# A change to a kernel

A Trainium2 kernel in Tile for eight cores. Each change is traced through the code before it is run; then its result is given, and at the end why.

## The inputs

From the reference program:

~~~python
D_MODEL = 2048
BATCH = 1
SEQ = 512
DEPTH = 1
FOX_HEAD_DIM = 128
FOX_WIDTH = D_MODEL // 2
FOX_HEADS = FOX_WIDTH // FOX_HEAD_DIM
RWKV_HEAD_DIM = 64
RWKV_WIDTH = D_MODEL // 2
RWKV_HEADS = RWKV_WIDTH // RWKV_HEAD_DIM
DECAY_LORA = max(32, int(round(D_MODEL ** 0.5 * 1.8 / 32)) * 32)
AAA_LORA = max(32, int(round(D_MODEL ** 0.5 * 1.8 / 32)) * 32)
Q_BLOCK = 128
RMS_EPS = 1e-6
GN_EPS = 64e-5
L2_EPS = 1e-12
FOX_SIZES = (FOX_WIDTH, FOX_WIDTH, FOX_WIDTH, FOX_WIDTH, FOX_HEADS)
RWKV_SIZES = (RWKV_WIDTH, RWKV_WIDTH, RWKV_WIDTH, RWKV_WIDTH, DECAY_LORA, AAA_LORA)
FOX_COLS = sum(FOX_SIZES)
RWKV_COLS = sum(RWKV_SIZES)
IN_COLS = FOX_COLS + RWKV_COLS + 2 * D_MODEL
kernel_name = "fox_rwkv7_gated_parallel_hybrid"
_drawn_inputs = setup_float32
def setup_float32(seed: int = 0) -> dict:
    key = jax.random.key(0)
    ks = jax.random.split(key, 20)
    n = jax.random.normal
    L, D = DEPTH, D_MODEL
    return {
        "x": n(ks[0], (BATCH, SEQ, D), jnp.float32),
        "norm_gain": 1.0 + 0.05 * n(ks[1], (L, D), jnp.float32),
        "w_in": n(ks[2], (L, D, IN_COLS), jnp.float32) * D ** -0.5,
        "fox_forget_bias": 3.0 + 0.5 * n(ks[3], (L, FOX_HEADS), jnp.float32),
        "rwkv_shift_mix": jax.random.uniform(ks[4], (L, RWKV_COLS), jnp.float32),
        "rwkv_w0": jax.random.uniform(ks[5], (L, RWKV_WIDTH), jnp.float32, -6.5, -1.5),
        "rwkv_w2": n(ks[6], (L, DECAY_LORA, RWKV_WIDTH), jnp.float32) * 0.5 * DECAY_LORA ** -0.5,
        "rwkv_a0": 0.1 * n(ks[7], (L, RWKV_WIDTH), jnp.float32),
        "rwkv_a2": n(ks[8], (L, AAA_LORA, RWKV_WIDTH), jnp.float32) * AAA_LORA ** -0.5,
        "rwkv_k_k": 0.85 + 0.05 * n(ks[9], (L, RWKV_WIDTH), jnp.float32),
        "rwkv_k_a": 1.0 + 0.05 * n(ks[10], (L, RWKV_WIDTH), jnp.float32),
        "rwkv_r_k": -0.04 + 0.02 * n(ks[11], (L, RWKV_HEADS, RWKV_HEAD_DIM), jnp.float32),
        "rwkv_ln_w": 1.0 + 0.05 * n(ks[12], (L, RWKV_WIDTH), jnp.float32),
        "rwkv_ln_b": 0.02 * n(ks[13], (L, RWKV_WIDTH), jnp.float32),
        "w_proj_fox": n(ks[14], (L, FOX_WIDTH, D), jnp.float32) * FOX_WIDTH ** -0.5,
        "w_proj_rwkv": n(ks[15], (L, RWKV_WIDTH, D), jnp.float32) * RWKV_WIDTH ** -0.5,
        "w_out": n(ks[16], (L, D, D), jnp.float32) * D ** -0.5,
        "final_norm_gain": 1.0 + 0.05 * n(ks[17], (D,), jnp.float32),
    }
def setup_float32(seed=0):
    import zlib
    import numpy as np
    out = dict(_drawn_inputs(seed))
    spreads = {}
    factors = {'rwkv_w2': 8.0,
     'rwkv_a0': 6.271,
     'rwkv_k_k': 4.531,
     'rwkv_k_a': 4.337,
     'rwkv_r_k': 4.888,
     'rwkv_ln_w': 4.73,
     'rwkv_ln_b': 8.0}
    for name, (base, spread) in spreads.items():
        noise = np.random.default_rng([zlib.crc32(name.encode()), seed]).standard_normal(out[name].shape)
        drawn = base * np.exp(spread * noise) if base else spread * noise
        out[name] = __import__('jax').numpy.asarray(drawn.astype(out[name].dtype))
    for name, factor in factors.items():
        out[name] = (out[name] * factor).astype(out[name].dtype)
    return out
def setup_inputs():
    return {k: jnp.asarray(v).astype(jnp.bfloat16) for k, v in setup_float32(0).items()}
~~~

## The kernel

This version passes the check below. Parts that the changes do not touch are left out, as marked.

~~~python
import math
from concourse import mybir
import concourse.bass as bass
BF = mybir.dt.bfloat16
F32 = mybir.dt.float32
ACT = mybir.ActivationFunctionType
ALU = mybir.AluOpType
AX = mybir.AxisListType
C8 = ("core_a", "core_b", "hbm")
GROUPS = [list(range(8))]
P = 128
T = 512
D = 2048
FOXW = 1024
RB = 4104
# ... lines 16 to 22 stand in the diff
        "fox_forget_bias": v,
        "rwkv_w0": v, "rwkv_a0": v, "rwkv_k_k": v, "rwkv_k_a": v,
        "rwkv_ln_w": v, "rwkv_ln_b": v,
        "rwkv_r_k": (None, C8, None),
        "rwkv_w2": (None, None, C8), "rwkv_a2": (None, None, C8),
        "w_proj_fox": (None, None, C8), "w_proj_rwkv": (None, None, C8),
        "w_out": (None, None, C8),
        "final_norm_gain": (C8,),
# ... lines 31 to 41 stand in the diff
        def at(shape, dt, name):
            return ap.tile(list(shape), dt, name=name, tag=SHARE.get(name, name))
        def psu(shape=(P, 512), dt=F32):
# ... lines 45 to 65 stand in the diff
        nc.scalar.dma_start(out=a2[:], in_=ins["rwkv_a2"][0])
        fb = cp.tile([1, 1], BF, name="fb")
# ... lines 68 to 116 stand in the diff
        sel(bd, [[64, 2], [0, 64]], ALU.is_ge, 63, -1)
        bd64 = cp.tile([P, P], BF, name="bd64")
        nc.vector.tensor_scalar(out=bd64[:], in0=bd, scalar1=1.0 / 64, scalar2=None, op0=ALU.mult)
        cmat = cp.tile([P, P], BF, name="cmat")
        nc.vector.tensor_sub(cmat[:], ident[:], bd64[:])
        m_ui = cp.tile([P, P], BF, name="m_ui")
        nc.gpsimd.tensor_copy(m_ui[:], bd)
        sel(m_ui[:], [[1, P]], ALU.is_ge, 0, -1)
        m_su = cp.tile([P, P], BF, name="m_su")
        nc.gpsimd.tensor_copy(m_su[:], bd)
        sel(m_su[:], [[1, P]], ALU.is_gt, 0, -1)
        m_nsu = cp.tile([P, P], BF, name="m_nsu")
        nc.gpsimd.tensor_scalar_mul(m_nsu[:], m_su[:], -1.0)
        m2 = cp.tile([P, 64, 2], BF, name="m2")
        nc.gpsimd.memset(m2[:], 0.0)
        nc.gpsimd.memset(m2[:, :, 0], -1.0)
        sel(m2[:, :, 0], [[-2, 64]], ALU.is_equal, -1, 1)
        m2t = cp.tile([P, 64, 2], BF, name="m2t")
        nc.gpsimd.memset(m2t[:], 0.0)
        nc.gpsimd.memset(m2t[:, :, 1], 1.0)
        sel(m2t[:, :, 1], [[-2, 64]], ALU.is_equal, 0, 1)
        LEV = [2, 4, 8, 16, 32]
        mx = {}
        for s in LEV:
            nb = 64 // s
            m = cp.tile([P, 4, nb, s], BF, name=f"mx{s}")
            nc.gpsimd.memset(m[:], 1.0)
            sel(m[:], [[0, 4], [-2 * s, nb], [0, s]], ALU.is_ge, -s, 1)
            sel(m[:], [[0, 4], [2 * s, nb], [0, s]], ALU.is_ge, 2 * s - 1, -1)
            mx[s] = m
        rst = cp.tile([P, 8, 64], F32, name="rst")
        nc.gpsimd.memset(rst[:], 1.0)
        nc.gpsimd.memset(rst[:, :, 0:1], 0.0)
        i2 = cp.tile([P, 64], BF, name="i2")
        nc.vector.tensor_copy(i2[0:64, :], ident[0:64, 0:64])
        nc.vector.tensor_copy(i2[64:128, :], ident[64:128, 64:128])
        xz = {}
        for s in LEV:
            for h in range(2):
                t = cp.tile([P, 512], BF, name=f"xz{s}_{h}")
                nc.gpsimd.memset(t[:], 0.0)
                xz[s, h] = t
        gtbd = cp.tile([P, 8, P], BF, name="gtbd")
        nc.gpsimd.memset(gtbd, 0.0)
        E = at([P, 8, 65], BF, "E")
        nc.gpsimd.memset(E[:, :, 0:1], 1.0)
        ut = cp.tile([P, 4, P], BF, name="ut")
        nc.gpsimd.memset(ut[:], 1.0)
        sel(ut[:, 0, :], [[1, P]], ALU.is_ge, 0, -1)
# ... lines 166 to 175 stand in the diff
        nc.vector.tensor_scalar(out=kah[:, 0:1], in0=pc[:, 19:20], scalar1=0.5, scalar2=None, op0=ALU.mult)
        nc.vector.tensor_scalar(out=kah[:, 1:2], in0=pc[:, 19:20], scalar1=-0.5, scalar2=1.0, op0=ALU.mult, op1=ALU.add)
        omu = cp.tile([P, 6], F32, name="omu")
        nc.vector.tensor_scalar(out=omu[:], in0=pc[:, 23:29], scalar1=-1.0, scalar2=1.0, op0=ALU.mult, op1=ALU.add)
        rkbd = cp.tile([P, P], BF, name="rkbd")
        nc.vector.tensor_scalar(out=rkbd, in0=bd, scalar1=pc[:, 20:21], scalar2=None, op0=ALU.mult)
        eps6 = cp.tile([P, 1], F32, name="eps6")
# ... lines 183 to 209 stand in the diff
            nc.gpsimd.memset(t1[:, 0:1], 0.0)
            nc.scalar.activation(t1[0:m, 1:513], ps[0:m, :], ACT.Identity, scale=pc[0:m, 23 + j:24 + j])
            o = at([P, T], dt, "sh" + name)
            nc.vector.scalar_tensor_tensor(out=o[0:m, :], in0=ps[0:m, :], scalar=omu[0:m, j:j + 1],
                                           in1=t1[0:m, 0:512], op0=ALU.mult, op1=ALU.add)
# ... lines 215 to 222 stand in the diff
        nc.tensor.matmul(psd, lhsT=w2[:], rhs=thw[0:96, :], start=True, stop=True)
        sg = bt("sg", F32)
        nc.scalar.activation(sg[:], psd, ACT.Tanh, bias=w0h[:, 0:1], scale=0.5)
        ld = bt("ld", F32)
        V.tensor_scalar(out=ld, in0=sg[:], scalar1=-CDEC / 2, scalar2=-CDEC / 2, op0=ALU.mult, op1=ALU.add)
        cum = bt("cum", F32)
        V.tensor_tensor_scan(cum[:], rst[:].rearrange("p a b -> p (a b)"), ld, 0.0, ALU.mult, ALU.add)
        nc.scalar.activation(E[:, :, 1:65], cum[:].rearrange("p (a b) -> p a b", b=64), ACT.Exp)
        Em = bt("Em")
        nc.scalar.activation(Em[:], cum[:], ACT.Exp, scale=-1.0)
        ks = shifted(proj(w_k), 1, "k")
        kkr = bt("kkr")
# ... lines 235 to 249 stand in the diff
        nc.scalar.activation(tha[:], psa[:], ACT.Tanh, bias=w0h[:, 1:2], scale=0.5)
        av = bt("av")
        V.tensor_scalar(out=av[:], in0=tha[:], scalar1=0.5, scalar2=0.5, op0=ALU.mult, op1=ALU.add)
        fa = bt("fa")
        V.tensor_scalar(out=fa[:], in0=tha[:], scalar1=kah[:, 0:1], scalar2=kah[:, 1:2], op0=ALU.mult, op1=ALU.add)
        kp = bt("kp")
        V.tensor_mul(kp[:], ks[:], fa[:])
        b = bt("b")
        V.tensor_mul(b[:], kk[:], av[:])
        def c8(t):
            return t[:].rearrange("p (a b) -> p a b", b=64)
        WC = E[:, :, 64:65].to_broadcast([P, 8, 64])
        kt = bt("kt")
        V.tensor_tensor(out=c8(kt), in0=c8(kk), in1=E[:, :, 0:64], op=ALU.mult)
        btl = bt("btl")
        V.tensor_mul(btl[:], b[:], Em[:])
        ktl = bt("ktl")
        V.tensor_mul(ktl[:], kp[:], Em[:])
        bh = bt("bh")
        V.tensor_tensor(out=c8(bh), in0=c8(btl), in1=WC, op=ALU.mult)
        kh = bt("kh")
        V.tensor_tensor(out=c8(kh), in0=c8(ktl), in1=WC, op=ALU.mult)
        rr = shifted(proj(w_r), 0, "r")
        rt = bt("rt")
        V.tensor_tensor(out=c8(rt), in0=c8(rr), in1=E[:, :, 1:65], op=ALU.mult)
        def gram(l, r, h):
            ps = psw((P, 4, P))
            for p in range(4):
                nc.tensor.matmul(ps[:, p, :], lhsT=l[64 * h:64 * h + 64, p * P:(p + 1) * P],
                                 rhs=r[64 * h:64 * h + 64, p * P:(p + 1) * P], start=True, stop=True)
            return ps
        def mb(m):
            return m.unsqueeze(1).to_broadcast([P, 4, P])
        idb = mb(ident[:])
        LT, Dm, DT = [], [], []
        GB1 = at([P, 4, 4, P], BF, "GB1")
        GB2 = at([P, 4, 4, P], BF, "GB2")
        for h in range(2):
            ps = gram(btl, kt, h)
            lt = bt(f"LT{h}", shape=(P, 4, P))
            V.tensor_tensor(out=lt[:], in0=ps[:], in1=mb(m_nsu[:]), op=ALU.mult)
            LT.append(lt)
            ps = gram(kt, btl, h)
            d = GB2[:, h]
            V.tensor_tensor(out=d, in0=ps[:], in1=mb(m2[:].rearrange("p a b -> p (a b)")), op=ALU.mult)
            V.tensor_tensor(out=d, in0=d, in1=idb, op=ALU.add)
            Dm.append(d)
            dt_ = GB2[:, 2 + h]
            V.tensor_tensor(out=dt_, in0=lt[:], in1=mb(m2t[:].rearrange("p a b -> p (a b)")), op=ALU.mult)
            V.tensor_tensor(out=dt_, in0=dt_, in1=idb, op=ALU.add)
            DT.append(dt_)
        for s in LEV:
            nb = 64 // s
            def half(t, j, p=None):
                if p is None:
                    return t.rearrange("q (n two s) -> q n two s", two=2, s=s)[:, :, j, :]
                return t[:, p * P:(p + 1) * P].rearrange("q (n two s) -> q n two s", two=2, s=s)[:, :, j, :]
            for h in range(2):
                fD = Dm[h].rearrange("q a b -> q (a b)")
                fDT = DT[h].rearrange("q a b -> q (a b)")
                X = xz[s, h]
                ps = psw((P, 4, nb, s))
                for p in range(4):
                    nc.tensor.matmul(ps[:, p], lhsT=LT[h][:, p, :], rhs=half(fD, 0, p), start=True, stop=True)
                V.tensor_tensor(out=half(X[:], 0), in0=ps[:].rearrange("q a n s -> q (a n) s"),
                                in1=mx[s][:].rearrange("q a n s -> q (a n) s"), op=ALU.mult)
                if s != LEV[-1]:
                    ps = psw((P, 4, nb, s))
                    for p in range(4):
                        nc.tensor.matmul(ps[:, p], lhsT=DT[h][:, p, :], rhs=half(X[:], 0, p), start=True, stop=False)
                        nc.tensor.matmul(ps[:, p], lhsT=ident[:], rhs=half(fD, 0, p), start=False, stop=True)
                    nc.scalar.activation(half(fD, 0), ps[:].rearrange("q a n s -> q (a n) s"), ACT.Copy)
                ps = psw((P, 4, nb, s))
                for p in range(4):
                    nc.tensor.matmul(ps[:, p], lhsT=X[:, p * P:(p + 1) * P], rhs=half(fDT, 1, p), start=True, stop=False)
                    nc.tensor.matmul(ps[:, p], lhsT=ident[:], rhs=half(fDT, 1, p), start=False, stop=True)
                nc.scalar.activation(half(fDT, 1), ps[:].rearrange("q a n s -> q (a n) s"), ACT.Copy)
        vr = shifted(proj(w_v), 2, "v")
        KX = bt("KX", shape=(P, 4, 2, P))
        Vt = bt("Vt", shape=(P, 4, P))
        bht = bt("bht", shape=(P, 4, P))
        kht = bt("kht", shape=(P, 4, P))
        def ttr(src):
            ps = psw((P, 4, P), BF)
            for p in range(4):
                nc.tensor.transpose(ps[:, p, :], src[:, p * P:(p + 1) * P], ident[:])
            return ps
        ps = ttr(kt)
        nc.scalar.activation(KX[:, :, :, 0:64], ps[:].rearrange("q a (h k) -> q a h k", h=2), ACT.Copy)
        ps = ttr(bh)
        nc.scalar.activation(bht[:], ps[:], ACT.Copy)
        ps = ttr(kh)
        nc.scalar.activation(kht[:], ps[:], ACT.Copy)
        ps = ttr(vr)
        V.tensor_copy(Vt[:], ps[:])
        BmT, AbT, AkT = [], [], []
        for h in range(2):
            for jj, (lst, l, r, m, n) in enumerate( ((BmT, ktl, kt, m_su, "BmT"), (AbT, btl, rt, m_ui, "AbT"), (AkT, ktl, rt, m_ui, "AkT"))):
                ps = gram(l, r, h)
                t = GB1[:, 2 * h + jj] if jj < 2 else bt(f"{n}{h}", shape=(P, 4, P))[:]
                V.tensor_tensor(out=t, in0=ps[:], in1=mb(m[:]), op=ALU.mult)
                lst.append(t)
        ps = psw((P, 4, 2, 64))
# ... lines 353 to 355 left out
        nc.scalar.activation(KX[:, :, :, 64:128], ps[:], ACT.Copy)
        nPQ = bt("nPQ", shape=(P, 4, 2, P))
        for h in range(2):
            ps = psw((P, 4, P))
            for p in range(4):
                nc.tensor.matmul(ps[:, p, :], lhsT=DT[h][:, p, :], rhs=KX[:, p, h, :], start=True, stop=True)
            if h == 0:
                nc.scalar.activation(nPQ[:, :, h, :], ps[:], ACT.Copy, scale=-1.0)
            else:
                V.tensor_scalar(out=nPQ[:, :, h, :], in0=ps[:], scalar1=-1.0, scalar2=None, op0=ALU.mult)
        dW = bt("dW", shape=(P, 8, 64))
        V.tensor_tensor(out=dW[:], in0=i2[:].unsqueeze(1).to_broadcast([P, 8, 64]), in1=WC, op=ALU.mult)
        hg = [ph.tile([P, 512], F32, name=f"hg{e}") for e in range(2)]
        for e in range(2):
            rw = slice(64 * e, 64 * e + 64)
            for h in range(2):
                po = slice(64 * h, 64 * h + 64)
                for p in range(4):
                    nc.tensor.matmul(hg[e][po, p * 64:(p + 1) * 64], lhsT=nPQ[rw, p, h, 0:64], rhs=bht[rw, p, po],
                                     start=(p == 0), stop=False, skip_group_check=True)
                for p in range(4):
                    o = hg[e][po, 256 + p * 64:256 + (p + 1) * 64]
                    nc.tensor.matmul(o, lhsT=kht[rw, p, po], rhs=Vt[rw, p, po], start=False, stop=False, skip_group_check=True)
                    nc.tensor.matmul(o, lhsT=bht[rw, p, po], rhs=nPQ[rw, p, h, 64:128], start=False, stop=(p == 3),
                                     skip_group_check=True)
            g4 = gtbd.rearrange("q (a two) k -> q a two k", two=2)[:, :, e, :]
            d4 = dW[:].rearrange("q (a two) k -> q a two k", two=2)[:, :, e, :]
            for h in range(2):
                po = slice(64 * h, 64 * h + 64)
                V.tensor_tensor(out=g4[po, :, po], in0=hg[e][po, 0:256].rearrange("q (a k) -> q a k", k=64),
                                in1=d4[po], op=ALU.add)
        ps = psw((P, 4, P))
        for h in range(2):
            for p in range(4):
                nc.tensor.matmul(ps[64 * h:64 * h + 64, p, :], lhsT=nPQ[:, p, h, 0:64], rhs=AbT[h][:, p, :],
                                 start=True, stop=True)
        RhT = bt("RhT")
        V.tensor_tensor(out=RhT[:], in0=ps[:].rearrange("q a b -> q (a b)"), in1=rt[:], op=ALU.add)
        Y = [psw((P, 512)) for h in range(2)]
        for h in range(2):
            po = slice(64 * h, 64 * h + 64)
            for p in range(4):
                nc.tensor.matmul(Y[h][po, p * P:(p + 1) * P], lhsT=Vt[:, p, po], rhs=AkT[h][:, p, :],
                                 start=(p == 0), stop=False, skip_group_check=True)
                nc.tensor.matmul(Y[h][po, p * P:(p + 1) * P], lhsT=nPQ[:, p, h, 64:128], rhs=AbT[h][:, p, :],
                                 start=False, stop=False, skip_group_check=True)
        S = bt("S", shape=(P, 8, 64))
        for c in range(8):
            p, e = c // 2, c % 2
            o = hg[e][:, 256 + p * 64:256 + (p + 1) * 64]
            if c > 0:
                for h in range(2):
                    po = slice(64 * h, 64 * h + 64)
                    nc.tensor.matmul(Y[h][po, c * 64:(c + 1) * 64], lhsT=S[po, c, :], rhs=RhT[po, c * 64:(c + 1) * 64],
                                     start=False, stop=(c == 7), skip_group_check=True)
                if c < 7:
                    nc.tensor.matmul(o, lhsT=gtbd[:, c, :], rhs=S[:, c, :], start=False, stop=True, skip_group_check=True)
            if c < 7:
                V.tensor_copy(S[:, c + 1, :], o)
        zs = shifted(proj(w_zb), 3, "z")
        thz = bt("thz")
        nc.scalar.activation(thz[:], zs[:], ACT.Tanh, scale=0.5)
        zb = bt("zb")
        V.tensor_scalar(out=thz[:], in0=thz[:], scalar1=0.5, scalar2=0.5, op0=ALU.mult, op1=ALU.add)
        V.tensor_mul(zb[:], thz[:], zs[:])
        rk = bt("rk")
        V.tensor_mul(rk[:], rr[:], kp[:])
        psb = psw()
        nc.tensor.matmul(psb[:], lhsT=rkbd, rhs=rk[:], start=True, stop=True)
        bv = bt("bv")
        V.tensor_mul(bv[:], psb[:], vr[:])
        bz = bt("bz")
        V.scalar_tensor_tensor(out=bz[:], in0=bv[:], scalar=pc[:, 22:23], in1=zb[:], op0=ALU.add, op1=ALU.mult)
        zw = bt("zw")
        V.tensor_scalar(out=zw[:], in0=zb[:], scalar1=pc[:, 21:22], scalar2=None, op0=ALU.mult)
        yT = bt("yT")
        V.tensor_copy(yT[0:64, :], Y[0][0:64, :])
        nc.scalar.activation(yT[64:128, :], Y[1][64:128, :], ACT.Copy)
        pyc = psw()
        nc.tensor.matmul(pyc[:], lhsT=cmat[:], rhs=yT[:], start=True, stop=True)
        ysq = bt("ysq")
        nc.scalar.activation(ysq[:], pyc[:], ACT.Square)
# ... lines 438 to 464 stand in the diff
        nc.scalar.activation(fe[:], fabs[:], ACT.Exp, scale=-1.0)
        fln = bt("fln", F32, shape=(P, 4))
        nc.scalar.activation(fln[:], fe[:], ACT.Ln, bias=1.0)
        lf = bt("lf", F32, shape=(P, 4))
        V.scalar_tensor_tensor(out=lf[:], in0=fl[:], scalar=0.0, in1=fln[:], op0=ALU.min, op1=ALU.subtract)
        lfs = [bt(f"lfs{j}", BF, shape=(P, 4)) for j in range(3)]
        rem = bt("rem", F32, shape=(P, 4))
        V.tensor_scalar(out=rem[:], in0=lf[:], scalar1=-1.0, scalar2=None, op0=ALU.mult)
        for j in range(3):
            V.tensor_copy(lfs[j][:], rem[:])
            if j < 2:
                V.tensor_sub(rem[:], rem[:], lfs[j][:])
        pc_b = psw()
        first = True
        for bk in range(4):
            for j in range(3):
                nc.tensor.matmul(pc_b[:, bk * P:T], lhsT=lfs[j][:, bk:bk + 1].to_broadcast([P, P]),
                                 rhs=ut[:, 0:4 - bk, :], start=first, stop=(bk == 3 and j == 2), skip_group_check=True)
                first = False
        cbn = bt("cbn", F32)
        nc.scalar.activation(cbn[:], pc_b[:], ACT.Copy)
        qT = bt("qT")
        ps = proj(w_fq)
        nc.scalar.activation(qT[:], ps[:], ACT.Copy, scale=P ** -0.5)
        kT = bt("kT")
        ps = proj(w_fk)
        nc.scalar.activation(kT[:], ps[:], ACT.Copy)
        ps = proj(w_fz)
        fth = bt("fth")
        nc.scalar.activation(fth[:], ps[:], ACT.Tanh, scale=0.5)
        fzs = bt("fzs")
        V.scalar_tensor_tensor(out=fzs[:], in0=fth[:], scalar=1.0, in1=ps[:], op0=ALU.add, op1=ALU.mult)
        PT = [bt(f"PT{k}", shape=(P, 4 - k, P)) for k in range(4)]
        for i in range(4):
            n = (i + 1) * P
            ps = psw()
            nc.tensor.matmul(ps[:, 0:n], lhsT=qT[:, i * P:n], rhs=kT[:, 0:n], start=True, stop=False, skip_group_check=True)
            nc.tensor.matmul(ps[:, i * P:n], lhsT=ident[:], rhs=cneg[:], start=False, stop=True, skip_group_check=True)
            lg = tp.tile([P, T], F32, name="lg")
            V.tensor_add(lg[:, 0:n], ps[:, 0:n], cbn[:, 0:n])
            nm = tp.tile([P, 1], F32, name="nm")
            V.tensor_reduce(out=nm[:], in_=lg[:, 0:n], axis=AX.X, op=ALU.max, negate=True)
            pr = tp.tile([P, T], BF, name="pr")
            sm = tp.tile([P, 1], F32, name="sm")
            nc.scalar.activation(pr[:, 0:n], lg[:, 0:n], ACT.Exp, bias=nm[:], accum_out=sm[:])
            rcp = tp.tile([P, 1], F32, name="rcp")
            V.reciprocal(rcp[:], sm[:])
            V.tensor_scalar(out=pr[:, 0:n], in0=pr[:, 0:n], scalar1=rcp[:], scalar2=None, op0=ALU.mult)
            pst = psw((P, 4, P), BF)
            for k in range(i + 1):
                nc.tensor.transpose(pst[:, k, :], pr[:, k * P:(k + 1) * P], ident[:])
            for k in range(i + 1):
                nc.any.tensor_copy(PT[k][:, i - k, :], pst[:, k, :])
        po_ = psw()
        for k in range(4):
            nc.tensor.matmul(po_[:, k * P:T], lhsT=vx[:, k, :], rhs=PT[k][:], start=(k == 0), stop=(k == 3),
                             skip_group_check=True)
        oaT = bt("oaT")
        V.scalar_tensor_tensor(out=oaT[:], in0=po_[:], scalar=0.5, in1=fzs[:], op0=ALU.mult, op1=ALU.mult)
        sga, sgb = [], []
        for w, lst, n in ((w_ga, sga, "ga"), (w_gb, sgb, "gb")):
            for j in range(2):
                ps = proj(w, P, j * P)
                t = bt(f"{n}{j}")
# ... lines 529 to 566 stand in the diff
            snd = at([P, 260], BF, f"snd{t}")
            jk = tp.tile([P, 256], BF, name="jk")
# ... lines 569 to 579 stand in the diff
            r2 = tp.tile([P, 1], F32, name="r2")
            nc.gpsimd.tensor_tensor(out=r2[:], in0=s2[:], in1=mhalf[:, 0:1], op=ALU.pow)
# ... lines 582 to 584 stand in the diff
~~~

## The check

Each version is built for the chip and then run in the instruction-level simulator with its race detector on. The run must end, and the outputs must be finite and agree with the reference within bounds. A version can fail by a data race, a semaphore race, a deadlock, NaN or inf, wrong values, a read of memory that it has not written, or a refusal by the build. The simulator fills memory that was never written with NaN and refuses most reads of bytes that still belong to an earlier tile. Tile gives a tile its slot at its first write; tiles of one tag take their slots in the order in which the code first writes them, while other ready work may be reordered; a deadlock over slots is found when the kernel is built.

## Change 1, to the kernel above

~~~diff
--- before.py
+++ after.py
@@ -16,7 +16,7 @@
 GA = 4104 + 4288
 GB = GA + 2048
 CDEC = math.exp(-0.5)
-SHARE = {'cbn': 'ssm', 'qT': 't1wd', 'kT': 't1ad', 'fth': 't1k', 'fzs': 't1r', 'vx': 't1v', 'KX': 'w_wd', 'nPQ': 'w_ad', 'GB1': 'xn0', 'GB2': 'xn1', 'yT': 'kkr', 'ysq': 'sq', 'yn': 'b', 'y2': 'av', 'thz': 'thw', 'rk': 'fa', 'bv': 'tha', 'zw': 'shwd', 'bz': 'shad', 'ma0': 't1wd', 'ma1': 't1ad', 'm0': 'sq', 'm1': 'b', 'mb0': 'kkr', 'mb1': 'av', 've': 'sg', 'rstd': 'ld', 'yo0': 'xt0', 'yo1': 'xt1', 'yo2': 'xt2', 'yo3': 'xt3', 'rcv0': 'w_fvf', 'rcv1': 'w_fq', 'rcv2': 'w_fk', 'rcv3': 'w_fz', 'mall0': 'w_ga', 'mall1': 'w_gb', 'oa_all': 'w_kr', 'ob_all': 'w_vz'}
+SHARE = {'cbn': 'cum', 'qT': 't1wd', 'kT': 't1ad', 'fth': 't1k', 'fzs': 't1r', 'vx': 't1v', 'yT': 'kkr', 'ysq': 'sq', 'yn': 'b', 'y2': 'av', 'thz': 'thw', 'rk': 'fa', 'bv': 'tha', 'zw': 'shwd', 'bz': 'shad', 'ma0': 't1wd', 'ma1': 't1ad', 'm0': 'sq', 'm1': 'b', 'mb0': 'kkr', 'mb1': 'av', 've': 'sg', 'rstd': 'ld', 'yo0': 'w_fq', 'yo1': 'w_fk', 'yo2': 'w_fz', 'yo3': 'w_fvf'}
 def input_shard_spec():
     v = (None, C8)
     return {
@@ -31,11 +31,11 @@
     }
 def kernel(tc, ins, outs):
     nc = tc.nc
+    V = nc.vector
     x = ins["x"][0]
     win = ins["w_in"][0]
     out = outs[0][0]
     spid = nc.sync.partition_id()
-    gpid = nc.gpsimd.partition_id()
     with tc.sbuf_pool(name="const", bufs=1) as cp, tc.sbuf_pool(name="act", bufs=1) as ap, tc.sbuf_pool(name="tmp", bufs=2) as tp, \
             tc.psum_pool(name="pu", bufs=2) as pu, tc.psum_pool(name="pw", bufs=4) as pw, \
             tc.psum_pool(name="ph", bufs=1) as ph:
@@ -45,21 +45,63 @@
             return pu.tile(list(shape), dt, name="u", tag="u")
         def psw(shape=(P, 512), dt=F32):
             return pw.tile(list(shape), dt, name="w", tag="w")
-        xt = [at([P, D], BF, f"xt{i}") for i in range(4)]
-        for i in range(4):
-            nc.sync.dma_start(out=xt[i][:], in_=x[i * P:(i + 1) * P, :])
-        prm = cp.tile([32, P], BF, name="prm")
+        dep = mybir.DependencyInfo(mybir.DependencyClass.Sync, mybir.DependencyReason.DATA)
+        prg = cp.tile([16, P], BF, name="prg")
+        nc.scalar.dma_start(out=prg[:], in_=ins["norm_gain"][0].rearrange("(k p) -> k p", p=P))
+        xh = at([P, 1024], BF, "xh")
+        for hf in range(2):
+            nc.sync.dma_start(out=xh[64 * hf:64 * hf + 64, :], in_=x[bass.ds(spid * 64, 64), 1024 * hf:1024 * hf + 1024])
+        hT = at([P, 4, 8, 2, 2, 64], BF, "hT")
+        lor = [at([96, T], BF, f"lor{j}") for j in range(2)]
+        oa_all = at([P, 8, T], BF, "oa_all")
+        ob_all = at([P, 8, T], BF, "ob_all")
+        mall = [at([P, 8, T], BF, f"mall{j}") for j in range(2)]
+        rcvs = [at([P, 8, 260], BF, f"rcv{t}") for t in range(4)]
+        shared = [hT[:], lor[0][:], lor[1][:], oa_all[:], ob_all[:]] + [t[:] for t in mall + rcvs]
+        cm = tc.collective(replica_groups=GROUPS, shared_outs=shared, sems=13)
+        cc = cm.__enter__()
+        nsem = [0]
+        def send(dst, src, pat="R p f -> S p R f"):
+            i = nsem[0]
+            nsem[0] += 1
+            inc = cc.remote_dma_broadcast_einops(dst, src, remote_sem=cc.sems[i], repeat=pat)
+            cc.wait_inc(cc.sems[i], inc, acquire=[dst])
+        chain = []
+        def queued(inst, lag=2):
+            if len(chain) >= lag:
+                tc.add_manual_dep(inst.ins, chain[-lag].ins.name, dep, reason="bounded load queue")
+            chain.append(inst)
+        def wcols(t, col, n, dyn=None, pieces=1):
+            for j in range(pieces):
+                kk = 16 // pieces
+                rows = win[j * kk * P:(j + 1) * kk * P]
+                src = rows[:, bass.ds(spid * (n if dyn is None else dyn) + col, n)]
+                with nc.allow_non_contiguous_dma(reason="narrow column slices"):
+                    queued(nc.sync.dma_start(out=t[:, j * kk:(j + 1) * kk, :], in_=src.rearrange("(k p) c -> p k c", p=P)))
+        w_fvf = at([P, 16, 154], BF, "w_fvf")
+        wkr = at([P, 2, 16, P], BF, "w_kr")
+        wvz = at([P, 2, 16, P], BF, "w_vz")
+        w_k, w_r, w_v, w_zb = wkr[:, 0], wkr[:, 1], wvz[:, 0], wvz[:, 1]
+        w_fq = at([P, 16, P], BF, "w_fq")
+        w_fk = at([P, 16, P], BF, "w_fk")
+        w_fz = at([P, 16, P], BF, "w_fz")
+        w_ga = at([P, 16, 256], BF, "w_ga")
+        w_gb = at([P, 16, 256], BF, "w_gb")
+        wcols(w_fvf[:, :, 0:P], 2048, P)
+        wcols(w_fvf[:, :, P:P + 1], 4096, 1)
+        wcols(w_fvf[:, :, 129:141], RB + 4096, 12)
+        wcols(w_fvf[:, :, 141:153], RB + 4192, 12)
+        prm = cp.tile([16, P], BF, name="prm")
         nc.vector.memset(prm[:], 0.0)
-        nc.scalar.dma_start(out=prm[0:16, :], in_=ins["norm_gain"][0].rearrange("(k p) -> k p", p=P))
+        mu = ins["rwkv_shift_mix"]
+        nc.scalar.dma_start(out=prm[11:13, 0:96], in_=mu[0, 4096:4288].rearrange("(a b) -> a b", b=96))
         for j, n in enumerate(["rwkv_w0", "rwkv_a0", "rwkv_k_k", "rwkv_k_a"]):
-            nc.scalar.dma_start(out=prm[16 + j:17 + j, :], in_=ins[n][0:1, :])
-        nc.scalar.dma_start(out=prm[20:21, :], in_=ins["rwkv_r_k"].rearrange("o h n -> o (h n)"))
-        nc.scalar.dma_start(out=prm[21:22, :], in_=ins["rwkv_ln_w"][0:1, :])
-        nc.scalar.dma_start(out=prm[22:23, :], in_=ins["rwkv_ln_b"][0:1, :])
-        mu = ins["rwkv_shift_mix"]
-        nc.scalar.dma_start(out=prm[27:29, 0:96], in_=mu[0, 4096:4288].rearrange("(a b) -> a b", b=96))
-        nc.gpsimd.dma_start(out=prm[23:27, :],
-                            in_=mu[0, 0:4096].rearrange("(a c) -> a c", c=1024)[:, bass.ds(gpid * P, P)])
+            nc.scalar.dma_start(out=prm[j:1 + j, :], in_=ins[n][0:1, :])
+        nc.sync.dma_start(out=prm[7:11, :],
+                          in_=mu[0, 0:4096].rearrange("(a c) -> a c", c=1024)[:, bass.ds(spid * P, P)])
+        nc.scalar.dma_start(out=prm[4:5, :], in_=ins["rwkv_r_k"].rearrange("o h n -> o (h n)"))
+        nc.scalar.dma_start(out=prm[5:6, :], in_=ins["rwkv_ln_w"][0:1, :])
+        nc.scalar.dma_start(out=prm[6:7, :], in_=ins["rwkv_ln_b"][0:1, :])
         w2 = at([96, P], BF, "w2")
         a2 = at([96, P], BF, "a2")
         nc.scalar.dma_start(out=w2[:], in_=ins["rwkv_w2"][0])
@@ -68,49 +110,79 @@
         nc.scalar.dma_start(out=fb[:], in_=ins["fox_forget_bias"][0:1, :])
         fgb = cp.tile([P, 256], BF, name="fgb")
         nc.scalar.dma_start(out=fgb[:], in_=ins["final_norm_gain"][:].partition_broadcast(P))
-        def wload(name, col, n, dyn=True, t=None):
-            t = at([P, 16, n], BF, name) if t is None else t
-            src = win[:, bass.ds(spid * n + col, n)] if dyn else win[:, col:col + n]
-            nc.sync.dma_start(out=t[:], in_=src.rearrange("(k p) c -> p k c", p=P))
-            return t
-        wkr = at([P, 2, 16, P], BF, "w_kr")
-        wvz = at([P, 2, 16, P], BF, "w_vz")
-        w_wd = wload("w_wd", RB + 4096, 96, False)
-        w_k = wload("w_k", RB + 1024, P, t=wkr[:, 0])
-        w_ad = wload("w_ad", RB + 4192, 96, False)
-        w_r = wload("w_r", RB, P, t=wkr[:, 1])
-        w_v = wload("w_v", RB + 2048, P, t=wvz[:, 0])
-        w_zb = wload("w_zb", RB + 3072, P, t=wvz[:, 1])
-        w_fvf = at([P, 16, 130], BF, "w_fvf")
-        nc.sync.dma_start(out=w_fvf[:, :, 0:P],
-                          in_=win[:, bass.ds(spid * P + 2048, P)].rearrange("(k p) c -> p k c", p=P))
-        with nc.allow_non_contiguous_dma(reason="one forget column"):
-            nc.sync.dma_start(out=w_fvf[:, :, P:P + 1],
-                              in_=win[:, bass.ds(spid + 4096, 1)].rearrange("(k p) c -> p k c", p=P))
-        w_fq = wload("w_fq", 0, P)
-        w_fk = wload("w_fk", 1024, P)
-        w_fz = wload("w_fz", 3072, P)
-        w_ga = wload("w_ga", GA, 256)
-        w_gb = wload("w_gb", GB, 256)
-        w_pf = at([P, 8, 256], BF, "w_pf")
-        nc.sync.dma_start(out=w_pf[:], in_=ins["w_proj_fox"][0].rearrange("(k p) c -> p k c", p=P))
-        w_pr = at([P, 8, 256], BF, "w_pr")
-        nc.sync.dma_start(out=w_pr[:], in_=ins["w_proj_rwkv"][0].rearrange("(k p) c -> p k c", p=P))
-        w_o = at([P, 16, 256], BF, "w_o")
-        nc.sync.dma_start(out=w_o[:], in_=ins["w_out"][0].rearrange("(k p) c -> p k c", p=P))
-        xs = at([P, 4, 256], BF, "xs")
-        nc.sync.dma_start(out=xs[:], in_=x[:, bass.ds(spid * 256, 256)].rearrange("(t p) c -> p t c", p=P))
+        wcols(w_k, RB + 1024, P)
         ident = cp.tile([P, P], BF, name="ident")
         nc.gpsimd.memset(ident[:], 1.0)
         nc.gpsimd.affine_select(out=ident[:], in_=ident[:], pattern=[[-1, P]], compare_op=ALU.is_equal,
                                 fill=0.0, base=0, channel_multiplier=1)
-        mhalf = cp.tile([P, 512], F32, name="mhalf")
+        mhalf = cp.tile([P, 8], F32, name="mhalf")
         nc.gpsimd.memset(mhalf[:], -0.5)
         ones_r = cp.tile([1, P], BF, name="ones_r")
         nc.gpsimd.memset(ones_r[:], 1.0)
         def sel(t, pattern, op, base, cm, fill=0.0):
             nc.gpsimd.affine_select(out=t, in_=t, pattern=pattern, compare_op=op, fill=fill, base=base,
                                     channel_multiplier=cm)
+        pgs = psw((P, 16), BF)
+        nc.tensor.transpose(pgs[:], prg[:], ident[0:16, 0:16])
+        gc = cp.tile([P, 16], F32, name="gc")
+        nc.vector.tensor_copy(gc[:], pgs[:])
+        pairm = cp.tile([P, P], F32, name="pairm")
+        nc.vector.memset(pairm[:], 0.0)
+        for i0 in range(2):
+            for j0 in range(2):
+                nc.vector.tensor_copy(pairm[64 * i0:64 * i0 + 64, 64 * j0:64 * j0 + 64], ident[64 * i0:64 * i0 + 64, 64 * i0:64 * i0 + 64])
+        xn = at([P, 1024], BF, "xn")
+        ss = tp.tile([P, 1], F32, name="ss")
+        nc.scalar.activation(xn[:], xh[:], ACT.Square, accum_out=ss[:])
+        pss0 = psw((P, 1))
+        nc.tensor.matmul(pss0[:], lhsT=pairm[:], rhs=ss[:], start=True, stop=True)
+        ms = tp.tile([P, 1], F32, name="ms")
+        nc.vector.tensor_scalar(out=ms[:], in0=pss0[:], scalar1=1.0 / D, scalar2=1e-6, op0=ALU.mult, op1=ALU.add)
+        rs = tp.tile([P, 1], F32, name="rs")
+        nc.gpsimd.tensor_tensor(out=rs[:], in0=ms[:], in1=mhalf[:, 0:1], op=ALU.pow)
+        nc.vector.tensor_scalar(out=xn[:], in0=xh[:], scalar1=rs[:], scalar2=None, op0=ALU.mult)
+        hs = at([P, 4, 2, 2, 64], BF, "hs")
+        for g in range(4):
+            pt = psw((P, 2, P), BF)
+            for j in range(2):
+                nc.tensor.transpose(pt[:, j, :], xn[:, (2 * g + j) * P:(2 * g + j + 1) * P], ident[:])
+            for j in range(2):
+                kb = 2 * g + j
+                if g % 2 == 0:
+                    nc.vector.tensor_tensor(
+                        out=hs[:, g, j], in0=pt[:, j, :].rearrange("p (h t) -> p h t", h=2),
+                        in1=gc[:, kb:kb + 9:8].unsqueeze(2).to_broadcast([P, 2, 64]), op=ALU.mult)
+                else:
+                    for hf in range(2):
+                        nc.scalar.activation(hs[:, g, j, hf], pt[:, j, 64 * hf:64 * hf + 64], ACT.Copy,
+                                             scale=gc[:, kb + 8 * hf:kb + 8 * hf + 1])
+            send(hT[:, g].rearrange("p r a b t -> p r (a b t)"), hs[:, g].rearrange("p a b t -> p (a b t)"))
+        KORD = [(g, j, hf) for g in range(4) for j in range(2) for hf in range(2)]
+        def kidx(q):
+            return 2 * q[0] + q[1] + 8 * q[2]
+        def hrhs(q):
+            return hT[:, q[0], :, q[1], q[2], :]
+        nc.vector.tensor_copy(wkr[0:1, 1, 0, 0:1], hT[0:1, 0, 0, 0, 0, 0:1])
+        wcols(w_r, RB, P, pieces=2)
+        wcols(w_v, RB + 2048, P, pieces=2)
+        wcols(w_zb, RB + 3072, P, pieces=2)
+        wcols(w_fq, 0, P, pieces=2)
+        wcols(w_fk, 1024, P, pieces=2)
+        wcols(w_fz, 3072, P, pieces=2)
+        wcols(w_ga, GA, 256, pieces=2)
+        wcols(w_gb, GB, 256, pieces=2)
+        w_pf = at([P, 8, 256], BF, "w_pf")
+        queued(nc.sync.dma_start(out=w_pf[:], in_=ins["w_proj_fox"][0].rearrange("(k p) c -> p k c", p=P)))
+        w_pr = at([P, 8, 256], BF, "w_pr")
+        queued(nc.sync.dma_start(out=w_pr[:], in_=ins["w_proj_rwkv"][0].rearrange("(k p) c -> p k c", p=P)))
+        w_o = at([P, 16, 256], BF, "w_o")
+        queued(nc.sync.dma_start(out=w_o[:], in_=ins["w_out"][0].rearrange("(k p) c -> p k c", p=P)))
+        xs = at([P, 4, 256], BF, "xs")
+        queued(nc.sync.dma_start(out=xs[:], in_=x[:, bass.ds(spid * 256, 256)].rearrange("(t p) c -> p t c", p=P)))
+        pps = psw((P, 16), BF)
+        nc.tensor.transpose(pps[:], prm[:], ident[0:16, 0:16])
+        pc = cp.tile([P, 32], F32, name="pc")
+        nc.vector.tensor_copy(pc[:, 16:32], pps[:])
         bd = cp.tile([P, P], BF, name="bd")
         nc.gpsimd.memset(bd, 1.0)
         sel(bd, [[-64, 2], [0, 64]], ALU.is_ge, 0, 1)
@@ -166,10 +238,6 @@
         cneg = cp.tile([P, P], BF, name="cneg")
         nc.gpsimd.memset(cneg[:], 0.0)
         sel(cneg[:], [[-1, P]], ALU.is_ge, 0, 1, fill=-1e30)
-        pps = psw((P, 32), BF)
-        nc.tensor.transpose(pps[:], prm[:], ident[0:32, 0:32])
-        pc = cp.tile([P, 32], F32, name="pc")
-        nc.vector.tensor_copy(pc[:], pps[:])
         w0h = cp.tile([P, 2], F32, name="w0h")
         nc.vector.tensor_scalar(out=w0h[:], in0=pc[:, 16:18], scalar1=0.5, scalar2=None, op0=ALU.mult)
         kah = cp.tile([P, 2], F32, name="kah")
@@ -183,27 +251,10 @@
         nc.gpsimd.memset(eps6[:], 1e-6)
         epsg = cp.tile([P, 1], F32, name="epsg")
         nc.gpsimd.memset(epsg[:], 64e-5)
-        hT = at([P, 16, T], BF, "hT")
-        for i in range(4):
-            xn = at([P, D], BF, f"xn{i % 2}")
-            ss = tp.tile([P, 1], F32, name="ss")
-            nc.scalar.activation(xn[:], xt[i][:], ACT.Square, accum_out=ss[:])
-            ms = tp.tile([P, 1], F32, name="ms")
-            nc.vector.tensor_scalar(out=ms[:], in0=ss[:], scalar1=1.0 / D, scalar2=1e-6, op0=ALU.mult, op1=ALU.add)
-            rs = tp.tile([P, 1], F32, name="rs")
-            nc.gpsimd.tensor_tensor(out=rs[:], in0=ms[:], in1=mhalf[:, 0:1], op=ALU.pow)
-            nc.vector.tensor_scalar(out=xn[:], in0=xt[i][:], scalar1=rs[:], scalar2=None, op0=ALU.mult)
-            for g in range(2):
-                pt = psw((P, 8, P), BF)
-                for k in range(8):
-                    nc.tensor.transpose(pt[:, k, :], xn[:, (g * 8 + k) * P:(g * 8 + k + 1) * P], ident[:])
-                nc.vector.tensor_tensor(
-                    out=hT[:, g * 8:(g + 1) * 8, i * P:(i + 1) * P], in0=pt[:],
-                    in1=pc[:, g * 8:(g + 1) * 8].unsqueeze(2).to_broadcast([P, 8, P]), op=ALU.mult)
         def proj(w, m=P, c0=0):
             ps = psu()
-            for k in range(16):
-                nc.tensor.matmul(ps[0:m, :], lhsT=w[:, k, c0:c0 + m], rhs=hT[:, k, :], start=(k == 0), stop=(k == 15))
+            for i, q in enumerate(KORD):
+                nc.tensor.matmul(ps[0:m, :], lhsT=w[:, kidx(q), c0:c0 + m], rhs=hrhs(q), start=(i == 0), stop=(i == 15))
             return ps
         def shifted(ps, j, name, m=P, dt=BF):
             t1 = at([P, 520], BF, "t1" + name)
@@ -215,8 +266,26 @@
             return o
         def bt(name, dt=BF, shape=(P, T)):
             return at(shape, dt, name)
-        V = nc.vector
-        wd = shifted(proj(w_wd, 96), 4, "wd", 96)
+        vx = bt("vx", shape=(P, 4, P))
+        fl = bt("fl", F32, shape=(P, 4))
+        lo = bt("lo", shape=(P, 4, 24))
+        for t in range(4):
+            ps = psw((P, 154))
+            for i, q in enumerate(KORD):
+                nc.tensor.matmul(ps[:, 0:153], lhsT=hT[:, q[0], 2 * t:2 * t + 2, q[1], q[2], :], rhs=w_fvf[:, kidx(q), 0:153],
+                                 start=(i == 0), stop=False)
+            nc.tensor.matmul(ps[:, 128:129], lhsT=ones_r[:], rhs=fb[:], start=False, stop=True)
+            V.tensor_copy(lo[:, t, :], ps[:, 129:153])
+            nc.scalar.activation(vx[:, t, :], ps[:, 0:P], ACT.Copy)
+            V.tensor_copy(fl[:, t:t + 1], ps[:, 128:129])
+        for j in range(2):
+            ps = psw((12, 4, P), BF)
+            for t in range(4):
+                nc.tensor.transpose(ps[:, t, :], lo[:, t, 12 * j:12 * j + 12], ident[:])
+            ls = at([12, T], BF, f"ls{j}")
+            V.tensor_copy(ls[:], ps[:].rearrange("p a b -> p (a b)"))
+            send(lor[j][:], ls[:], "R p f -> S (R p) f")
+        wd = shifted(lor[0], 4, "wd", 96)
         thw = bt("thw")
         nc.scalar.activation(thw[0:96, :], wd[0:96, :], ACT.Tanh)
         psd = psw()
@@ -235,15 +304,22 @@
         V.tensor_scalar(out=kkr[:], in0=ks[:], scalar1=pc[:, 18:19], scalar2=None, op0=ALU.mult)
         sq = bt("sq")
         nc.scalar.activation(sq[:], kkr[:], ACT.Square)
-        pss = psw()
-        nc.tensor.matmul(pss[:], lhsT=bd, rhs=sq[:], start=True, stop=True)
-        ssm = bt("ssm", F32)
+        pss = psw((P, 4, 2))
+        for p in range(4):
+            nc.tensor.matmul(pss[:, p, :], lhsT=sq[:, p * P:(p + 1) * P], rhs=bd[:, 0:P:64], start=True, stop=True)
+        ssm = bt("ssm", F32, shape=(P, 4, 2))
         V.tensor_scalar(out=ssm[:], in0=pss[:], scalar1=1e-24, scalar2=None, op0=ALU.max)
-        rn = bt("rn", F32)
-        nc.gpsimd.tensor_tensor(out=rn[:], in0=ssm[:], in1=mhalf[:], op=ALU.pow)
+        rnf = bt("rnf", F32, shape=(P, 4, 2))
+        nc.gpsimd.tensor_tensor(out=rnf[:].rearrange("p a b -> p (a b)"), in0=ssm[:].rearrange("p a b -> p (a b)"),
+                                in1=mhalf[:], op=ALU.pow)
+        rnh = bt("rnh", BF, shape=(P, 4, 2, 64))
+        V.tensor_copy(rnh[:], rnf[:].unsqueeze(3).to_broadcast([P, 4, 2, 64]))
+        rn = psw((P, 4, P))
+        for p in range(4):
+            nc.tensor.matmul(rn[:, p, :], lhsT=rnh[:, p].rearrange("p h k -> p (h k)"), rhs=ident[:], start=True, stop=True)
         kk = bt("kk")
-        V.tensor_mul(kk[:], kkr[:], rn[:])
-        ad = shifted(proj(w_ad, 96), 5, "ad", 96)
+        V.tensor_mul(kk[:], rn[:].rearrange("p a b -> p (a b)"), kkr[:])
+        ad = shifted(lor[1], 5, "ad", 96)
         psa = psw()
         nc.tensor.matmul(psa[:], lhsT=a2[:], rhs=ad[0:96, :], start=True, stop=True)
         tha = bt("tha")
@@ -438,27 +514,15 @@
         pvar = psw()
         nc.tensor.matmul(pvar[:], lhsT=bd64[:], rhs=ysq[:], start=True, stop=True)
         ve = bt("ve", F32)
-        nc.scalar.activation(ve[:], pvar[:], ACT.Identity, bias=epsg[:])
+        nc.scalar.activation(ve[:], pvar[:], ACT.Sqrt, bias=epsg[:])
         rstd = bt("rstd", F32)
-        nc.gpsimd.tensor_tensor(out=rstd, in0=ve[:], in1=mhalf[:], op=ALU.pow)
+        V.reciprocal(rstd[:], ve[:])
         yn = bt("yn")
         V.tensor_mul(yn[:], pyc[:], rstd)
         y2 = bt("y2")
         V.tensor_mul(y2[:], yn[:], zw[:])
         obT = bt("obT")
         V.tensor_add(obT[:], y2[:], bz[:])
-        ob_all = at([P, 8, T], BF, "ob_all")
-        oa_all = at([P, 8, T], BF, "oa_all")
-        vx = bt("vx", shape=(P, 4, P))
-        fl = bt("fl", F32, shape=(P, 4))
-        for t in range(4):
-            ps = psu((P, 130))
-            for k in range(16):
-                nc.tensor.matmul(ps[:, 0:129], lhsT=hT[:, k, t * P:(t + 1) * P], rhs=w_fvf[:, k, 0:129],
-                                 start=(k == 0), stop=False)
-            nc.tensor.matmul(ps[:, 128:129], lhsT=ones_r[:], rhs=fb[:], start=False, stop=True)
-            nc.scalar.activation(vx[:, t, :], ps[:, 0:P], ACT.Copy)
-            V.tensor_copy(fl[:, t:t + 1], ps[:, 128:129])
         fabs = bt("fabs", F32, shape=(P, 4))
         nc.scalar.activation(fabs[:], fl[:], ACT.Abs)
         fe = bt("fe", F32, shape=(P, 4))
@@ -529,38 +593,30 @@
                 nc.scalar.activation(t[:], ps[:], ACT.Tanh, scale=0.5)
                 V.tensor_scalar(out=t[:], in0=t[:], scalar1=0.5, scalar2=0.5, op0=ALU.mult, op1=ALU.add)
                 lst.append(t)
-        def allgather(dst, src, pat="R p f -> S p R f"):
-            with tc.collective(replica_groups=GROUPS, shared_outs=[dst], sems=1) as cc:
-                (recv,) = cc.sems
-                inc = cc.remote_dma_broadcast_einops(dst, src, remote_sem=recv, repeat=pat)
-                cc.wait_inc(recv, inc, acquire=[dst])
-        allgather(oa_all[:], oaT[:])
-        ma = []
-        for j in range(2):
-            ps = psu()
-            for k in range(8):
-                nc.tensor.matmul(ps[:], lhsT=w_pf[:, k, j * P:(j + 1) * P], rhs=oa_all[:, k, :], start=(k == 0), stop=(k == 7))
-            t = bt(f"ma{j}")
-            V.tensor_mul(t[:], ps[:], sga[j][:])
-            ma.append(t)
-        allgather(ob_all[:], obT[:])
-        mall = []
-        for j in range(2):
-            ps = psu()
-            for k in range(8):
-                nc.tensor.matmul(ps[:], lhsT=w_pr[:, k, j * P:(j + 1) * P], rhs=ob_all[:, k, :], start=(k == 0), stop=(k == 7))
-            t = bt(f"mb{j}")
-            V.tensor_mul(t[:], ps[:], sgb[j][:])
-            m = bt(f"m{j}")
-            V.tensor_add(m[:], t[:], ma[j][:])
-            dst = at([P, 8, T], BF, f"mall{j}")
-            allgather(dst[:], m[:])
-            mall.append(dst)
+        send(oa_all[:], oaT[:])
+        send(ob_all[:], obT[:])
+        HT = 256
+        for hf in range(2):
+            tk = slice(hf * HT, hf * HT + HT)
+            m = bt(f"m{hf}", shape=(P, 2, HT))
+            for j in range(2):
+                ps = psw((P, 2, HT))
+                for k in range(8):
+                    nc.tensor.matmul(ps[:, 0, :], lhsT=w_pf[:, k, j * P:(j + 1) * P], rhs=oa_all[:, k, tk], start=(k == 0), stop=(k == 7))
+                for k in range(8):
+                    nc.tensor.matmul(ps[:, 1, :], lhsT=w_pr[:, k, j * P:(j + 1) * P], rhs=ob_all[:, k, tk], start=(k == 0), stop=(k == 7))
+                t1 = tp.tile([P, HT], BF, name="mt1")
+                V.tensor_mul(t1[:], ps[:, 0, :], sga[j][:, tk])
+                t2 = tp.tile([P, HT], BF, name="mt2")
+                V.tensor_mul(t2[:], ps[:, 1, :], sgb[j][:, tk])
+                V.tensor_add(m[:, j, :], t1[:], t2[:])
+            send(mall[hf][:], m[:].rearrange("p a b -> p (a b)"))
         for t in range(4):
+            hf, tc0 = t // 2, (t % 2) * P
             ps = psw((P, 256))
-            for j in range(2):
-                for c in range(8):
-                    nc.tensor.matmul(ps[:], lhsT=mall[j][:, c, t * P:(t + 1) * P], rhs=w_o[:, 2 * c + j, :],
+            for c in range(8):
+                for j in range(2):
+                    nc.tensor.matmul(ps[:], lhsT=mall[hf][:, c, j * HT + tc0:j * HT + tc0 + P], rhs=w_o[:, 2 * c + j, :],
                                      start=(j == 0 and c == 0), stop=(j == 1 and c == 7))
             tt = tp.tile([P, 256], F32, name="tt")
             V.tensor_add(tt[:], ps[:], xs[:, t, :])
@@ -569,11 +625,11 @@
             nc.gpsimd.memset(snd[:, 258:260], 0.0)
             sq1 = tp.tile([P, 1], F32, name="sq1")
             nc.scalar.activation(jk[:], tt[:], ACT.Square, accum_out=sq1[:])
+            V.tensor_mul(snd[:, 0:256], tt[:], fgb[:])
             V.tensor_copy(snd[:, 256:257], sq1[:])
             V.tensor_sub(snd[:, 257:258], sq1[:], snd[:, 256:257])
-            V.tensor_mul(snd[:, 0:256], tt[:], fgb[:])
-            rcv = at([P, 8, 260], BF, f"rcv{t}")
-            allgather(rcv[:], snd)
+            rcv = rcvs[t]
+            send(rcv[:], snd[:])
             s2 = tp.tile([P, 1], F32, name="s2")
             V.tensor_reduce(out=s2[:], in_=rcv[:, :, 256:258], axis=AX.XY, op=ALU.add)
             V.tensor_scalar(out=s2[:], in0=s2[:], scalar1=1.0 / D, scalar2=1e-6, op0=ALU.mult, op1=ALU.add)
@@ -582,3 +638,4 @@
             yo = at([P, 8, 256], BF, f"yo{t}")
             V.tensor_scalar(out=yo[:], in0=rcv[:, :, 0:256], scalar1=r2[:], scalar2=None, op0=ALU.mult)
             nc.sync.dma_start(out=out[t * P:(t + 1) * P, :], in_=yo[:].rearrange("p a b -> p (a b)"))
+        cm.__exit__(None, None, None)
~~~

### Trace

1. The diff in order.
   - SHARE: `cbn` moves to tag `cum`; `vx` stays on `t1v`; KX, nPQ, GB1, GB2, the rcv, mall and oa_all/ob_all shares go; `yo*` move to `w_fq`, `w_fk`, `w_fz`, `w_fvf`.
   - `V` is defined early; `gpid` goes.
   - Loads: `prg` takes the gains and `xh` takes 64 tokens in two halves. The shared buffers are `hT`, `lor`, `oa_all`, `ob_all`, `mall`, `rcvs`. One collective has `sems=13`, with a `send` helper and queued loads. `w_fvf` grows to 154 columns and `prm` shrinks to 16 rows.
   - Norm: each core normalises 64 tokens, sums squares through `pairm`, and sends `hs` in four groups. Parameters transpose into `pc[:, 16:32]`.
   - `proj` follows `KORD`. The `vx`/`fl`/`lo` loop moves early; LoRA products go out as `lor`.
   - `rn` comes from small matmuls; `rstd` from Sqrt and reciprocal.
   - The tail works by token halves, with sends of `oa_all`, `ob_all`, `mall` and `rcv`; the collective is exited at the end.

2. Parameter rows. `prm` row j lands in `pc` column 16+j. w0, a0, k_k and k_a are rows 0 to 3, giving 16 to 19. r_k, ln_w and ln_b are 4, 5, 6, giving 20, 21, 22. The mixes are rows 7:11 and 11:13, giving 23:27 and 27:29. `omu` reads 23:29. Unfilled rows and columns were zeroed by the memset. Columns 0:16 of `pc` are never written; do any reads reach them? The gains are now read from `gc`, and the printed reads of `pc` begin at 16. That closes it.

3. Norm. `xh` partition 64*hf+t holds token t, features 1024*hf onward. `pairm[i, j]` is 1 where i and j agree modulo 64, since each of four blocks copies a diagonal 64×64 block of `ident`. So `pss0` adds both halves of a token's squares. For g=0, j=0, kb=0: `gc[:, 0:9:8]` gives gains 0 and 8. For g=2, j=1, kb=5: `5:14:8` gives 5 and 13. ScalarE uses kb+8*hf, the same columns. `kidx` is 2g+j+8hf, so the first is 0 and the last (3,1,1) is 15; all 16 blocks occur once. `hrhs` is [P, 8, 64], 512 tokens in rank order. Values hold.

4. LoRA. Rank r computes columns 12r to 12r+11 of each 96. `ps[:, 129:153]` is 24 columns; the slices 12j:12j+12 are transposed into a (12, 4, P) bf16 tile of 1 KiB per partition, within a bank. The send pattern places them at partitions (R p), 8×12=96. `shifted` then reads 96 rows from SBUF. Both inputs start at partition 0, so the layout closes.

5. `rn`. `pss[:, p, :]` contracts the 128 channels with columns 0 and 64 of `bd`, giving one sum per head for each token: [P, 8] in all, matching `mhalf` [P, 8]. GpSimd reads `ssm` from SBUF, not PSUM. `rnh` repeats over 64 columns and the identity matmul transposes it back to channels by tokens. `V.tensor_mul` has one PSUM input, which the Trainium skill (PSUM page) permits as the limit for VectorE. `rstd` by Sqrt with bias `epsg` then reciprocal is 1/sqrt, the same quantity as the power −0.5.

6. Semaphores. Are 13 enough for `send`? Each call does `i = nsem[0]`, `nsem[0] += 1`, and then indexes `cc.sems[i]`; no line resets the count or reuses an entry.
   - The `for g in range(4)` body ends in `send(hT[:, g]...)`: i = 0, 1, 2, 3.
   - The `for j in range(2)` body sends `lor[j]`: i = 4, 5.
   - `send(oa_all[:], oaT[:])` takes 6 and `send(ob_all[:], obT[:])` takes 7.
   - The `for hf in range(2)` body sends `mall[hf]`: i = 8, 9.
   - The `for t in range(4)` body sends `rcv`: i = 10, 11, 12, 13.

   That is 14 calls. The shared list has 11 entries, but `hT` is sent four times, so 11+3=14 agrees. The earlier code wrote `sems=1` and unpacked `(recv,) = cc.sems`, so the sequence has exactly the requested length. With `sems=13` the valid indices are 0 to 12. At t=3, `cc.sems[13]` lies past the end, and the Python trace of the kernel stops with an index error before anything is scheduled. No condition guards the last trip.

7. Slot order on `t1v`. `vx` is written in the early t loop, but its last reader is `lhsT=vx[:, k, :]` in the `po_` matmul. The tile `t1v` is written in `shifted(proj(w_v), 2, "v")` and shares this one slot (bufs=1). Can `po_` finish before `t1v` is written? `po_` and the `pst` tiles take PSUM tag `w`, four slots. Tag `w` tiles are first written in code order, and `ttr(vr)` comes earlier on that tag. `ttr(vr)` needs `vr`, `vr` needs `t1v`, `t1v` needs `vx` released, and that needs `po_`, which must queue behind `ttr(vr)`. This is a cycle over slots. It would be found in scheduling, at exit of the context, which comes after the trace of step 6 has ended.

8. Other slots. `cbn` on `cum`: `cum` is last read by `Em`, long before. `yo3` on `w_fvf` and `yo0` to `yo2` on the projection weights come after all their readers. `qT` on `t1wd` follows the wd mix. These are free of cycles.

9. Order of small moves. The one-element copy from `hT` into `wkr[0:1, 1, 0, 0:1]` is overwritten by the `w_r` load, whose write after write Tile orders; it holds loads back until the first gather. `tensor_mul` into `snd[:, 0:256]` now precedes the two columns 256 and 257, on disjoint bytes, and the send comes last.

10. Weighing. The riskiest value changes, the norm and the feature order, come out right. Two faults are certain: the fourteenth send against thirteen semaphores, and the `vx`/`t1v` cycle. The first is met while the kernel's own Python is still being traced, before slots are assigned. The expected result is that the build stops with an index out of range on the semaphore list, and no run takes place. Only if the collective handed out more semaphores than asked would the slot deadlock be the outcome.

Verdict before the run: the build refuses it (chance of passing: 3 in 100).

### Result

The version was refused by the build.

~~~text
AssertionError: matmul: the stationary operand (lhsT) lowers to [[8192, 128], [256, 2], [1, 64]], which must be a [K, M] pattern with exactly one free dimension (got 3 dims including the partition dim); slice or rearrange lhsT so its free dims merge (the compiler back end: "RHS AP can only have one free dimension")
~~~

## Trying a fix

The refused lhsT is `hT[:, q[0], 2 * t:2 * t + 2, q[1], q[2], :]`: ranks step 2*2*64=256, tokens step 1, so 2 and 64 cannot merge under the row of 8192. The new `hT` layout set this off. One matmul per rank, on 64 output rows, supplies one free dimension and keeps the sends. Steps 6 and 7 name faults behind it: fourteen sends, and `vx` on `t1v`; `vx` can take dead `xh`. The printed tiles also total about 245 KiB per partition against 208 usable, because `oa_all`, `ob_all`, `mall` and `rcvs` hold 49,408 bytes from the start. A second collective, opened after the gate projections, lets them take dead weight slots; `yo` then moves to `w_pf`, `w_pr`, `GB1`, `GB2`. Semaphores become 6 and 8.

~~~diff
--- before.py
+++ after.py
@@ -17,5 +17,5 @@
 GB = GA + 2048
 CDEC = math.exp(-0.5)
-SHARE = {'cbn': 'cum', 'qT': 't1wd', 'kT': 't1ad', 'fth': 't1k', 'fzs': 't1r', 'vx': 't1v', 'yT': 'kkr', 'ysq': 'sq', 'yn': 'b', 'y2': 'av', 'thz': 'thw', 'rk': 'fa', 'bv': 'tha', 'zw': 'shwd', 'bz': 'shad', 'ma0': 't1wd', 'ma1': 't1ad', 'm0': 'sq', 'm1': 'b', 'mb0': 'kkr', 'mb1': 'av', 've': 'sg', 'rstd': 'ld', 'yo0': 'w_fq', 'yo1': 'w_fk', 'yo2': 'w_fz', 'yo3': 'w_fvf'}
+SHARE = {'cbn': 'cum', 'qT': 't1wd', 'kT': 't1ad', 'fth': 't1k', 'fzs': 't1r', 'vx': 'xh', 'yT': 'kkr', 'ysq': 'sq', 'yn': 'b', 'y2': 'av', 'thz': 'thw', 'rk': 'fa', 'bv': 'tha', 'zw': 'shwd', 'bz': 'shad', 'ma0': 't1wd', 'ma1': 't1ad', 'm0': 'sq', 'm1': 'b', 'mb0': 'kkr', 'mb1': 'av', 've': 'sg', 'rstd': 'ld', 'yo0': 'w_pf', 'yo1': 'w_pr', 'yo2': 'GB1', 'yo3': 'GB2', 'rcv0': 'w_fvf', 'rcv1': 'w_fq', 'rcv2': 'w_fk', 'rcv3': 'w_fz', 'mall0': 'w_ga', 'mall1': 'w_gb', 'oa_all': 'w_kr', 'ob_all': 'w_vz'}
 def input_shard_spec():
     v = (None, C8)
@@ -54,10 +54,6 @@
         hT = at([P, 4, 8, 2, 2, 64], BF, "hT")
         lor = [at([96, T], BF, f"lor{j}") for j in range(2)]
-        oa_all = at([P, 8, T], BF, "oa_all")
-        ob_all = at([P, 8, T], BF, "ob_all")
-        mall = [at([P, 8, T], BF, f"mall{j}") for j in range(2)]
-        rcvs = [at([P, 8, 260], BF, f"rcv{t}") for t in range(4)]
-        shared = [hT[:], lor[0][:], lor[1][:], oa_all[:], ob_all[:]] + [t[:] for t in mall + rcvs]
-        cm = tc.collective(replica_groups=GROUPS, shared_outs=shared, sems=13)
+        shared = [hT[:], lor[0][:], lor[1][:]]
+        cm = tc.collective(replica_groups=GROUPS, shared_outs=shared, sems=6)
         cc = cm.__enter__()
         nsem = [0]
@@ -272,8 +268,10 @@
         for t in range(4):
             ps = psw((P, 154))
-            for i, q in enumerate(KORD):
-                nc.tensor.matmul(ps[:, 0:153], lhsT=hT[:, q[0], 2 * t:2 * t + 2, q[1], q[2], :], rhs=w_fvf[:, kidx(q), 0:153],
-                                 start=(i == 0), stop=False)
-            nc.tensor.matmul(ps[:, 128:129], lhsT=ones_r[:], rhs=fb[:], start=False, stop=True)
+            for u in range(2):
+                pu_ = slice(64 * u, 64 * u + 64)
+                for i, q in enumerate(KORD):
+                    nc.tensor.matmul(ps[pu_, 0:153], lhsT=hT[:, q[0], 2 * t + u, q[1], q[2], :], rhs=w_fvf[:, kidx(q), 0:153],
+                                     start=(i == 0), stop=False)
+                nc.tensor.matmul(ps[pu_, 128:129], lhsT=ones_r[:, 0:64], rhs=fb[:], start=False, stop=True)
             V.tensor_copy(lo[:, t, :], ps[:, 129:153])
             nc.scalar.activation(vx[:, t, :], ps[:, 0:P], ACT.Copy)
@@ -286,4 +284,5 @@
             V.tensor_copy(ls[:], ps[:].rearrange("p a b -> p (a b)"))
             send(lor[j][:], ls[:], "R p f -> S (R p) f")
+        cm.__exit__(None, None, None)
         wd = shifted(lor[0], 4, "wd", 96)
         thw = bt("thw")
@@ -594,4 +593,12 @@
                 V.tensor_scalar(out=t[:], in0=t[:], scalar1=0.5, scalar2=0.5, op0=ALU.mult, op1=ALU.add)
                 lst.append(t)
+        oa_all = at([P, 8, T], BF, "oa_all")
+        ob_all = at([P, 8, T], BF, "ob_all")
+        mall = [at([P, 8, T], BF, f"mall{j}") for j in range(2)]
+        rcvs = [at([P, 8, 260], BF, f"rcv{t}") for t in range(4)]
+        shared = [oa_all[:], ob_all[:]] + [t[:] for t in mall + rcvs]
+        cm = tc.collective(replica_groups=GROUPS, shared_outs=shared, sems=8)
+        cc = cm.__enter__()
+        nsem[0] = 0
         send(oa_all[:], oaT[:])
         send(ob_all[:], obT[:])
~~~

Each lhsT is now 128 rows by 64 contiguous elements, and the two halves write different quadrants of the bank. The first collective makes six sends and the second eight, each with its own semaphore. The space total falls to roughly 197 KiB per partition. The new risks are the accumulation check on two half-height groups, the second collective's entry over reused slots, and the untried send of 12 rows into partition groups. Several untried calls together leave the odds about even. Chance of passing: 50 in 100.

The patched version passed the check.

The run confirms that one matmul per rank on 64 output rows is accepted and gives the right values; the patched version was not run on a chip. The patch cures the fault for the check. It gives up the single collective, so the tail buffers wait for dead weight slots, and doubles that loop's matmul count. The semaphore split, the move of `vx` and the space hunk were not tested alone, and no run showed an overflow at 245 KiB.

## Why change 1 failed

The rule is the one the assertion states: outside `perf_mode=DoubleRow`, a stationary operand may have exactly one free dimension, so its later dimensions must merge into one pair of step and count. The assertion is raised as that matmul is built, in the first trip of the early loop, before the tail is traced. The kernel before the change had this loop too, with fewer columns and later in the code, but its `hT` was `[P, 16, T]`, where `hT[:, k, t * P:(t + 1) * P]` is contiguous.

On a chip. The build refuses this version, so no program exists and nothing reaches a chip.

The trace in hindsight. The forecast was right, but by a wrong cause: step 6's fourteenth send decided it, and the build stopped much earlier, at an `lhsT`. Steps 3 and 4 passed over the loop without lowering its stationary slice.

Step 6 is right in its count but false in its outcome, "the Python trace of the kernel stops with an index error": the Python trace stops at the `lhsT` and never reaches the trip t=3. Step 10 is false: "the build stops with an index out of range on the semaphore list". The true stop is the matmul assertion in the early loop, after only the four `hT` sends. Its closing claim is false too: "Only if the collective handed out more semaphores than asked would the slot deadlock be the outcome"; the assertion precedes both.

The count of 14 sends against `sems=13` holds; the patched version makes the same 14 with 6 and 8 semaphores. The `vx`/`t1v` cycle of step 7 follows from the code, and the patched version moves `vx` to `xh`. Neither fault was met in a run, since both were mended together with the `lhsT`. No step of the trace totals the SBUF space.

To carry over. When a change alters the layout of a buffer or the slice that a matmul takes of it, lower every `lhsT` slice to steps and counts, and check that its free dimensions merge into one.
